# A change to a kernel

A Trainium2 kernel in Tile. Each change is traced through the code before it is run; then its result is given, and at the end why.

## The inputs

From the reference program:

~~~python
D_MODEL = 1024
BATCH = 1
SEQ = 1024
DEPTH = 1
CHUNK = 64
Q_BLOCK = 128
HEAD_DIM = 64
MIX_WIDTH = D_MODEL
A_WIDTH = MIX_WIDTH // 2
B_WIDTH = MIX_WIDTH - A_WIDTH
A_HEADS = A_WIDTH // HEAD_DIM
B_HEADS = B_WIDTH // HEAD_DIM
KV_LATENT = 128
IDX_HEADS = 4
IDX_DIM = 32
TOPK_MAX = 256
NUM_BUCKETS = 32
MAX_DISTANCE = 128
ROPE_BASE = 10000.0
RMS_EPS = 1e-6
GN_EPS = 1e-5
FFN_HIDDEN = ((-(-(8 * D_MODEL) // 3) + 255) // 256) * 256
IN_SIZES = [A_WIDTH, KV_LATENT, IDX_HEADS * IDX_DIM, IDX_DIM, IDX_HEADS,
            B_WIDTH, B_WIDTH, B_WIDTH, B_WIDTH]
IN_WIDTH = sum(IN_SIZES)
IN_OFFSETS = [int(o) for o in np.cumsum(IN_SIZES)[:-1]]
kernel_name = "hybrid_dsa_retention_chunk_causal"
_drawn_inputs = setup_inputs
def setup_inputs(seed: int = 0) -> dict:
    key = jax.random.key(seed)
    ks = jax.random.split(key, 20)
    f32 = jnp.float32
    def nrm(k, shape, fan_in):
        return jax.random.normal(k, shape, f32) * fan_in ** -0.5
    def gain(k, shape):
        return 1.0 + 0.02 * jax.random.normal(k, shape, f32)
    return {
        "x": jax.random.normal(ks[0], (BATCH, SEQ, D_MODEL), f32),
        "norm1_w": gain(ks[1], (DEPTH, D_MODEL)),
        "w_in": nrm(ks[2], (DEPTH, D_MODEL, IN_WIDTH), D_MODEL),
        "q_norm_w": gain(ks[3], (DEPTH, HEAD_DIM)),
        "k_norm_w": gain(ks[4], (DEPTH, HEAD_DIM)),
        "kv_norm_w": gain(ks[5], (DEPTH, KV_LATENT)),
        "w_uk": nrm(ks[6], (DEPTH, KV_LATENT, HEAD_DIM), KV_LATENT),
        "w_uv": nrm(ks[7], (DEPTH, KV_LATENT, HEAD_DIM), KV_LATENT),
        "rel_bias": 0.1 * jax.random.normal(ks[8], (NUM_BUCKETS, A_HEADS), f32),
        "ret_gn_w": gain(ks[9], (DEPTH, B_WIDTH)),
        "ret_gn_b": 0.02 * jax.random.normal(ks[10], (DEPTH, B_WIDTH), f32),
        "w_out": nrm(ks[11], (DEPTH, MIX_WIDTH, D_MODEL), MIX_WIDTH),
        "norm2_w": gain(ks[12], (DEPTH, D_MODEL)),
        "w_gate": nrm(ks[13], (DEPTH, D_MODEL, FFN_HIDDEN), D_MODEL),
        "w_up": nrm(ks[14], (DEPTH, D_MODEL, FFN_HIDDEN), D_MODEL),
        "w_down": nrm(ks[15], (DEPTH, FFN_HIDDEN, D_MODEL), FFN_HIDDEN),
    }
def setup_inputs(seed=0):
    import zlib
    import numpy as np
    out = dict(_drawn_inputs(seed))
    spreads = {}
    factors = {'q_norm_w': 8.0,
     'k_norm_w': 8.0,
     'kv_norm_w': 8.0,
     'rel_bias': 8.0,
     'ret_gn_w': 31.586,
     'ret_gn_b': 29.857,
     'norm2_w': 13.065}
    for name, (base, spread) in spreads.items():
        noise = np.random.default_rng([zlib.crc32(name.encode()), seed]).standard_normal(out[name].shape)
        drawn = base * np.exp(spread * noise) if base else spread * noise
        out[name] = __import__('jax').numpy.asarray(drawn.astype(out[name].dtype))
    for name, factor in factors.items():
        out[name] = (out[name] * factor).astype(out[name].dtype)
    return out
~~~

## The kernel

This version passes the check below.

~~~python
import numpy as np
import concourse.bass as bass
import concourse.tile as tile
from concourse import mybir
F32 = mybir.dt.float32
F32R = mybir.dt.float32r
BF16 = mybir.dt.bfloat16
U32 = mybir.dt.uint32
AF = mybir.ActivationFunctionType
OP = mybir.AluOpType
AX = mybir.AxisListType
PSUM = bass.MemoryType.PSUM
DRAM = bass.MemoryType.DRAM
S, D = 1024, 1024
NB = 8
KT = 8
H = 8
DH = 64
TOPK = 256
FFN = 2816
NH = FFN // 128
RMS_EPS = 1e-6
GN_EPS = 1e-5
C_Q, C_C, C_QB, C_KB, C_VB, C_GB = 0, 512, 804, 1316, 1828, 2340
NEG = -1.0e30
BIG = 3.0e38
def host_constants():
    f = np.float32
    pos = np.arange(S, dtype=np.float64)
    inv = 10000.0 ** (-np.arange(32, dtype=np.float64) / 32)
    ang = (pos.astype(f)[:, None] * inv.astype(f)[None, :]).astype(np.float64)
    cos = np.cos(ang).astype(f).reshape(NB, 128, 32).transpose(1, 0, 2)
    sin = np.sin(ang).astype(f).reshape(NB, 128, 32).transpose(1, 0, 2)
    lg = np.log1p(-(2.0 ** (-5.0 - np.arange(H, dtype=np.float64))))
    dq = np.exp((pos + 1.0)[:, None] * lg[None, :])
    dk = np.exp(-(pos + 1.0)[:, None] * lg[None, :]) * DH ** -0.5
    dec = np.concatenate([dq, dk], axis=1).astype(f).reshape(NB, 128, 16).transpose(1, 0, 2)
    rel = np.arange(384) - 255
    n = np.abs(rel)
    nf = np.maximum(n, 1).astype(f)
    large = 8 + (np.log(nf / f(8)) / f(np.log(16.0)) * f(8)).astype(np.int32)
    bucket = np.where(rel > 0, 16, 0) + np.where(n < 8, n, np.minimum(large, 15))
    bkt = np.zeros((32, 384), f)
    bkt[bucket, np.arange(384)] = 1.0
    bkt[15, :] -= 1.0
    bits = np.tile((np.uint32(1) << np.arange(32, dtype=np.uint32))[None, :], (128, 1))
    eye = np.eye(128, dtype=f)
    eye2 = np.concatenate([np.eye(64, dtype=f), np.eye(64, dtype=f)], axis=0)
    return {
        "cos": np.ascontiguousarray(cos), "sin": np.ascontiguousarray(sin),
        "dec": np.ascontiguousarray(dec), "bkt": bkt, "bits": bits, "eye": eye, "eye2": eye2,
        "causal": np.triu(np.ones((128, 128), f)),
    }
class Layer:
    def __init__(self, tc, a, out, stack):
        self.tc, self.nc, self.a, self.out = tc, tc.nc, a, out
        self.x = a["x"][0]
        self.w_in, self.w_out = a["w_in"][0], a["w_out"][0]
        self.w_gate, self.w_up, self.w_down = a["w_gate"][0], a["w_up"][0], a["w_down"][0]
        pool = lambda n, **k: stack.enter_context(tc.tile_pool(name=n, **k))
        self.per = pool("per", bufs=1)
        self.dr = pool("dr", bufs=1, space=DRAM)
    def pd(self, n=512):
        return self.ps.tile([128, 512], F32, tag="d", name="pd", bufs=self.nd)[:, :n]
    def pt(self, n=512):
        return self.ps.tile([128, 512], F32, tag="t", name="pt", bufs=self.nt)[:, :n]
    def sb(self, shape, dt=F32, tag=None, bufs=1):
        return self.per.tile(shape, dt, tag=tag, name=tag, bufs=bufs)
    def st(self, shape, dt=F32, tag=None, bufs=1):
        return self.stage.tile(shape, dt, tag=tag, name=tag, bufs=bufs)
    def L(self, n):
        return self.st([128, self.lmax], tag="L", bufs=2)[:, :n]
    def small(self, n, tag, dt=F32, bufs=4):
        return self.per.tile([128, n], dt, tag=tag, name=tag, bufs=bufs)
    def constants(self):
        nc, a = self.nc, self.a
        self.n1 = self.sb([128, KT], tag="n1")
        nc.sync.dma_start(self.n1, a["norm1_w"].rearrange("o (k p) -> p (o k)", p=128))
        self.eye = self.sb([128, 128], tag="eye")
        nc.sync.dma_start(self.eye, a["eye"])
        self.dec = self.st([128, NB, 16], tag="dec")
        nc.sync.dma_start(self.dec, a["dec"])
        self.half = self.sb([128, 16], tag="half")
        nc.vector.memset(self.half, -0.5)
    def constants1(self):
        nc, a = self.nc, self.a
        self.kvw = self.sb([128, 1], tag="kvw")
        nc.sync.dma_start(self.kvw, a["kv_norm_w"].rearrange("o p -> p o"))
        self.wukv = self.sb([128, 128], tag="wukv")
        nc.sync.dma_start(self.wukv[:, :64], a["w_uk"][0])
        nc.sync.dma_start(self.wukv[:, 64:], a["w_uv"][0])
        self.kw = self.sb([128, 1], tag="kw")
        self.qw = self.sb([128, 1], tag="qw")
        for s in range(2):
            nc.sync.dma_start(self.kw[64 * s:64 * s + 64], a["k_norm_w"].rearrange("o p -> p o"))
            nc.sync.dma_start(self.qw[64 * s:64 * s + 64], a["q_norm_w"].rearrange("o p -> p o"))
        nc.vector.tensor_scalar(self.qw, self.qw, DH ** -0.5, None, op0=OP.mult)
    def constants2(self):
        nc, a = self.nc, self.a
        self.eye2 = self.sb([128, 64], tag="eye2")
        nc.scalar.dma_start(self.eye2, a["eye2"])
        self.cos = self.st([128, NB, 32], tag="cos")
        self.sin = self.st([128, NB, 32], tag="sin")
        nc.scalar.dma_start(self.cos, a["cos"])
        nc.scalar.dma_start(self.sin, a["sin"])
        self.causal = self.st([128, 128], tag="causal")
        nc.scalar.dma_start(self.causal, a["causal"])
        self.gnw = self.st([128, 512], tag="gnw")
        self.gnb = self.st([128, 512], tag="gnb")
        nc.scalar.dma_start(self.gnw, a["ret_gn_w"].to_broadcast([128, 512]))
        nc.scalar.dma_start(self.gnb, a["ret_gn_b"].to_broadcast([128, 512]))
        self.n2 = self.sb([128, KT], tag="n2")
        nc.scalar.dma_start(self.n2, a["norm2_w"].rearrange("o (k p) -> p (o k)", p=128))
        self.bits = self.sb([128, 32], U32, tag="bits")
        nc.scalar.dma_start(self.bits, a["bits"])
        self.big = self.sb([128, 1], tag="big")
        nc.vector.memset(self.big, BIG)
        self.qmask = self.sb([128, 256], tag="qmask")
        nc.vector.memset(self.qmask, 0.0)
        nc.vector.memset(self.qmask[0:64, 192:256], NEG)
    def bias_tables(self):
        nc, a = self.nc, self.a
        rb = self.sb([32, 8], tag="rb")
        nc.scalar.dma_start(rb, a["rel_bias"])
        bkt = self.sb([128, 512], tag="rl", bufs=2)[:32, :384]
        nc.scalar.dma_start(bkt, a["bkt"])
        yield
        p = self.pt(384)
        nc.tensor.matmul(p[:8], rb, bkt, start=True, stop=True)
        f = self.sb([128, 512], tag="rl", bufs=2)[:8, :384]
        nc.vector.tensor_copy(f, p[:8])
        scr = self.dr.tile([128, 8, 384], F32, name="skew")
        nc.sync.dma_start(scr[:].rearrange("p h c -> h p c"), f[:, None, :].to_broadcast([8, 128, 384]))
        yield
        self.bias = self.sb([128, H, 256], tag="bias")
        full = scr[:]
        nc.sync.dma_start(self.bias, bass.AP(tensor=full.tensor, offset=full.offset + 127,
                                             ap=[[8 * 384 - 1, 128], [384, 8], [1, 256]]))
    def rsqrt(self, out, ssum, n, eps):
        nc = self.nc
        w = ssum.shape[1]
        t = self.small(16, "rq")[:, :w]
        nc.vector.tensor_scalar(t, ssum, 1.0 / n, eps, op0=OP.mult, op1=OP.add)
        nc.gpsimd.tensor_tensor(out, t, self.half[:, :w], op=OP.pow)
    def wpair(self):
        return (self.sb([128, 2336], F32R, tag="whi", bufs=2), self.sb([128, 2336], F32R, tag="wlo", bufs=2))
    def chunk(self, parts, n):
        nc = self.nc
        hi, lo = self.wpair()
        step = 4 if n <= 256 else 2
        hi = hi[:, :KT * n].rearrange("p (k n) -> p k n", n=n)
        lo = lo[:, :KT * n].rearrange("p (k n) -> p k n", n=n)
        for k0 in range(0, KT, step):
            raw = self.sb([128, 1024], tag="wraw", bufs=3)[:, :step * n].rearrange("p (k n) -> p k n", n=n)
            o = 0
            for src, c0, w in parts:
                nc.sync.dma_start(raw[:, :, o:o + w],
                                  src[k0 * 128:(k0 + step) * 128, c0:c0 + w].rearrange("(k p) n -> p k n", p=128))
                o += w
            nc.scalar.activation(hi[:, k0:k0 + step, :], raw, AF.Copy)
            nc.vector.tensor_tensor(lo[:, k0:k0 + step, :], raw, hi[:, k0:k0 + step, :].bitcast(F32), op=OP.subtract)
        return hi, lo
    def chunk_rows(self, src, r0, nr, c0):
        nc = self.nc
        hi, lo = self.wpair()
        hi = hi[:, :2048].rearrange("p (k n) -> p k n", n=512)
        lo = lo[:, :2048].rearrange("p (k n) -> p k n", n=512)
        for k0 in range(0, nr, 2):
            raw = self.sb([128, 1024], tag="wraw", bufs=3).rearrange("p (k n) -> p k n", n=512)
            nc.sync.dma_start(raw, src[r0 + k0 * 128:r0 + (k0 + 2) * 128, c0:c0 + 512].rearrange("(k p) n -> p k n", p=128))
            nc.scalar.activation(hi[:, k0:k0 + 2, :], raw, AF.Copy)
            nc.vector.tensor_tensor(lo[:, k0:k0 + 2, :], raw, hi[:, k0:k0 + 2, :].bitcast(F32), op=OP.subtract)
        return hi, lo
    def transpose_in(self, src, slot, scale):
        nc = self.nc
        for g in range(2):
            p = self.pt()
            for k in range(4):
                nc.tensor.transpose(p[:, k * 128:k * 128 + 128], src[g][:, k * 128:k * 128 + 128], self.eye)
            if scale is None:
                pv = p.rearrange("p (k n) -> p k n", n=128)
                hi = self.Thi[:, 4 * g:4 * g + 4, slot, :]
                nc.scalar.activation(hi, pv, AF.Copy)
                nc.vector.tensor_tensor(self.Tlo[:, 4 * g:4 * g + 4, slot, :], pv, hi.bitcast(F32), op=OP.subtract)
            else:
                for k in range(4):
                    kk = 4 * g + k
                    pk = p[:, k * 128:k * 128 + 128]
                    hi = self.Thi[:, kk, slot, :]
                    nc.scalar.activation(hi, pk, AF.Identity, scale=scale[:, kk:kk + 1])
                    nc.vector.scalar_tensor_tensor(self.Tlo[:, kk, slot, :], pk, scale[:, kk:kk + 1], hi.bitcast(F32),
                                                   op0=OP.mult, op1=OP.subtract)
    def x_load(self, b):
        self.xr[b] = [self.sb([128, 512], tag="mb_", bufs=8) for _ in range(2)]
        for s in range(2):
            self.nc.scalar.dma_start(self.xr[b][s], self.x[b * 128:(b + 1) * 128, 512 * s:512 * s + 512])
    def x_block(self, b):
        nc = self.nc
        xr = self.xr[b]
        self.transpose_in(xr, b % 4, self.n1)
        junk = self.sb([128, 512], BF16, tag="junk", bufs=1)
        ss = self.small(2, "ss2")
        for s in range(2):
            nc.scalar.activation(junk, xr[s], AF.Square, accum_out=ss[:, s:s + 1])
        nc.vector.tensor_tensor(ss[:, 0:1], ss[:, 0:1], ss[:, 1:2], op=OP.add)
        self.rsqrt(self.rstd[:, b:b + 1], ss[:, 0:1], D, RMS_EPS)
        nc.vector.tensor_scalar(self.rsh[:, b:b + 1], self.rstd[:, b:b + 1], 0.5, None, op0=OP.mult)
        nc.vector.tensor_scalar(self.sqk[:, b, :], self.dec[:, b, :], self.rstd[:, b:b + 1], None, op0=OP.mult)
    def token_major(self, p, slot, w):
        nc = self.nc
        hi, lo = w
        for k in range(KT):
            nc.tensor.matmul(p, self.Thi[:, k, slot, :], hi[:, k, :], start=(k == 0), stop=False)
            nc.tensor.matmul(p, self.Thi[:, k, slot, :], lo[:, k, :], start=False, stop=False)
            nc.tensor.matmul(p, self.Tlo[:, k, slot, :], hi[:, k, :], start=False, stop=(k == KT - 1))
            self.tick(0.33)
    def post_idx(self, b, p):
        nc = self.nc
        ci = self.st([128, 292], tag="ci", bufs=2)
        nc.scalar.activation(ci, p, AF.Identity, scale=self.rstd[:, b:b + 1])
        nc.vector.tensor_scalar(self.iw[:, b, :], ci[:, 288:292], 0.5, None, op0=OP.mult)
        if b >= 2:
            self.iq[b] = self.sb([128, 128], tag="iq", bufs=4)
            nc.vector.tensor_copy(self.iq[b], ci[:, 128:256])
        self.go("ret", self.keys(b, ci))
    def keys(self, b, ci):
        nc = self.nc
        junk = self.sb([128, 512], BF16, tag="junk", bufs=1)
        ss = self.small(2, "ssc")
        rc = self.small(2, "rc")
        nc.scalar.activation(junk[:, :128], ci[:, :128], AF.Square, accum_out=ss[:, 0:1])
        self.rsqrt(rc[:, 0:1], ss[:, 0:1], 128, RMS_EPS)
        pc = self.pt(128)
        nc.tensor.transpose(pc, ci[:, 0:128], self.eye)
        ct = self.st([128, 128], tag="ct", bufs=2)
        nc.scalar.activation(ct, pc, AF.Identity, scale=self.kvw)
        yield
        pk = self.pt(128)
        nc.tensor.matmul(pk, ct, self.wukv, start=True, stop=True)
        kv = self.st([128, 128], tag="kv", bufs=1)
        nc.scalar.activation(kv, pk, AF.Identity, scale=rc[:, 0:1])
        nc.scalar.activation(junk[:, :64], kv[:, :64], AF.Square, accum_out=ss[:, 1:2])
        self.rsqrt(rc[:, 1:2], ss[:, 1:2], DH, RMS_EPS)
        nc.vector.tensor_copy(self.V[:, b, 0:64], kv[:, 64:])
        nc.vector.tensor_tensor(self.V[:, b, 64:], kv[:, 64:], self.V[:, b, 0:64].bitcast(F32), op=OP.subtract)
        kn = self.st([128, 256], tag="kn", bufs=1)
        nc.vector.tensor_scalar(kn[:, :128].rearrange("p (r d) -> p r d", d=64),
                                kv[:, None, :64].to_broadcast([128, 2, 64]), rc[:, 1:2], None, op0=OP.mult)
        nc.vector.tensor_copy(kn[:, 128:].rearrange("p (r d) -> p r d", d=32),
                              ci[:, None, 256:288].to_broadcast([128, 4, 32]))
        yield
        yield
        ptr = self.pt(256)
        nc.tensor.transpose(ptr[:, 0:128], kn[:, 0:128], self.eye)
        nc.tensor.transpose(ptr[:, 128:256], kn[:, 128:256], self.eye)
        c = slice(b * 128, b * 128 + 128)
        nc.scalar.activation(self.kkhi[:, c], ptr[:, 0:128], AF.Identity, scale=self.kw)
        nc.vector.scalar_tensor_tensor(self.kklo[:, c], ptr[:, 0:128], self.kw, self.kkhi[:, c].bitcast(F32),
                                       op0=OP.mult, op1=OP.subtract)
        nc.scalar.activation(self.ikT[:, c], ptr[:, 128:256], AF.Copy)
        nc.vector.tensor_tensor(self.ikT[64:128, c], ptr[64:128, 128:256], self.ikT[64:128, c].bitcast(F32),
                                op=OP.subtract)
        self.keyed = b
        yield
    def post_q(self, b, c, p):
        nc = self.nc
        if c == 0:
            self.q[b] = self.sb([128, 512], tag="q", bufs=4)
        q = self.q[b][:, c * 256:(c + 1) * 256]
        nc.scalar.activation(q, p, AF.Identity, scale=self.rstd[:, b:b + 1])
        sq = self.st([128, 256], tag="t1", bufs=2)
        nc.scalar.activation(sq, q, AF.Square)
        ss = self.small(4, "ssq")
        nc.vector.tensor_reduce(ss, sq.rearrange("p (h d) -> p h d", d=DH), axis=AX.X, op=OP.add)
        self.rsqrt(self.rq[:, b, 4 * c:4 * c + 4], ss, DH, RMS_EPS)
    def post_qk(self, b, pr, p):
        nc = self.nc
        z = self.st([128, 256], tag="zqk", bufs=2)
        for u in range(4):
            col = (0 if u < 2 else 8) + 2 * pr + (u % 2)
            nc.scalar.activation(z[:, u * 64:u * 64 + 64], p[:, u * 64:u * 64 + 64], AF.Identity,
                                 scale=self.sqk[:, b, col:col + 1])
        z4 = z.rearrange("p (u s d) -> p u s d", s=2, d=32)
        t = self.st([128, 256], tag="t1", bufs=2)
        t4 = t.rearrange("p (u s d) -> p u s d", s=2, d=32)
        r = self.st([128, 256], tag="rqk", bufs=5)
        r4 = r.rearrange("p (u s d) -> p u s d", s=2, d=32)
        cb = self.cos[:, b, None, None, :].to_broadcast([128, 4, 2, 32])
        sbc = self.sin[:, b, None, :].to_broadcast([128, 4, 32])
        nc.vector.tensor_tensor(t4[:, :, 0, :], z4[:, :, 1, :], sbc, op=OP.mult)
        nc.vector.tensor_tensor(t4[:, :, 1, :], z4[:, :, 0, :], sbc, op=OP.mult)
        nc.vector.tensor_tensor(z4, z4, cb, op=OP.mult)
        nc.vector.tensor_tensor(r4[:, :, 0, :], z4[:, :, 0, :], t4[:, :, 0, :], op=OP.subtract)
        nc.vector.tensor_tensor(r4[:, :, 1, :], z4[:, :, 1, :], t4[:, :, 1, :], op=OP.add)
        self.rqk[b] = r
    def post_vg(self, b, pr, p):
        nc = self.nc
        v = self.st([128, 128], tag="v", bufs=3)
        nc.scalar.activation(v, p[:, :128], AF.Identity, scale=self.rstd[:, b:b + 1])
        gs = self.st([128, 128], tag="gs", bufs=3)
        nc.scalar.activation(gs, p[:, 128:256], AF.Tanh, scale=self.rsh[:, b:b + 1])
        nc.vector.scalar_tensor_tensor(gs, gs, 1.0, p[:, 128:256], op0=OP.add, op1=OP.mult)
        self.go("ret", self.retention(b, pr, self.rqk[b], v, gs))
    def retention(self, b, pr, r, v, sg):
        nc = self.nc
        pq = self.pt(256)
        nc.tensor.transpose(pq[:, 0:128], r[:, 0:128], self.eye)
        nc.tensor.transpose(pq[:, 128:256], r[:, 128:256], self.eye)
        qk = self.st([128, 256], tag="qkT", bufs=2)
        nc.scalar.activation(qk, pq, AF.Copy)
        yield
        sm = self.st([128, 256], tag="sm", bufs=2)
        for s in range(2):
            h = slice(64 * s, 64 * s + 64)
            pss = self.pt(128)
            nc.tensor.matmul(pss, qk[h, 128:256], qk[h, 0:128], start=True, stop=True)
            nc.vector.tensor_tensor(sm[:, 128 * s:128 * s + 128], pss, self.causal, op=OP.mult)
        yield
        py = self.pt(256)
        st = self.state[:, pr, :]
        if b < NB - 1:
            nc.tensor.matmul(py[:, 128:256], r[:, 128:256], v, start=True, stop=True)
        if b:
            nc.tensor.matmul(py[:, 0:128], qk[:, 0:128], st, start=True, stop=False)
        for s in range(2):
            h = slice(64 * s, 64 * s + 64)
            nc.tensor.matmul(py[:, h], sm[:, 128 * s:128 * s + 128], v[:, h], start=(b == 0), stop=(b == 0 or s == 1))
        if b < NB - 1:
            for s in range(2):
                h = slice(64 * s, 64 * s + 64)
                nc.vector.tensor_tensor(st[h, h], py[h, 128 + 64 * s:192 + 64 * s], st[h, h], op=OP.add)
        bn = self.small(12, "bn")
        mv = self.small(4, "mv")
        rg = self.small(2, "rg")
        for s in range(2):
            nc.vector.bn_stats(bn[:, 6 * s:6 * s + 6], py[:, 64 * s:64 * s + 64])
            nc.vector.bn_aggr(mv[:, 2 * s:2 * s + 2], bn[:, 6 * s:6 * s + 6])
        self.rsqrt(rg, mv.rearrange("p (s t) -> p s t", t=2)[:, :, 1], 1, GN_EPS)
        nm = self.small(2, "gm")
        nc.vector.scalar_tensor_tensor(nm, mv.rearrange("p (s t) -> p s t", t=2)[:, :, 0], -1.0, rg, op0=OP.mult, op1=OP.mult)
        if pr == 0:
            self.mb[b] = self.mtile("mb", b)
        c = slice(128 * pr, 128 * pr + 128)
        y = self.mb[b][:, c]
        for s in range(2):
            h = slice(64 * s, 64 * s + 64)
            nc.scalar.activation(y[:, h], py[:, h], AF.Identity, scale=rg[:, s:s + 1], bias=nm[:, s:s + 1])
        nc.vector.tensor_tensor(y, y, self.gnw[:, c], op=OP.mult)
        nc.vector.tensor_tensor(y, y, self.gnb[:, c], op=OP.add)
        nc.vector.scalar_tensor_tensor(y, y, self.rsh[:, b:b + 1], sg, op0=OP.mult, op1=OP.mult)
        yield
    def scores(self, b):
        nc = self.nc
        n = (b + 1) * 128
        while self.keyed < b:
            yield
        dup = self.sb([128, 512], tag="rl", bufs=2)
        nc.vector.tensor_copy(dup.rearrange("p (h r d) -> p h r d", r=4, d=32),
                              self.iq[b].rearrange("p (h d) -> p h d", d=32)[:, :, None, :].to_broadcast([128, 4, 4, 32]))
        yield
        pq = self.pt()
        for h in range(4):
            nc.tensor.transpose(pq[:, h * 128:h * 128 + 128], dup[:, h * 128:h * 128 + 128], self.eye)
        iqT = self.sb([128, 512], F32R, tag="iqT", bufs=1)
        nc.scalar.activation(iqT, pq, AF.Copy)
        for r0 in (32, 96):
            r = slice(r0, r0 + 32)
            nc.vector.tensor_tensor(iqT[r], pq[r], iqT[r].bitcast(F32), op=OP.subtract)
        yield
        yield
        sc = self.st([128, n if b < 4 else 1024], tag=f"sc{b}" if b < 4 else "sc", bufs=1 if b < 4 else 2)[:, :n]
        self.sc[b] = sc
        for c0 in range(0, n, 512):
            w = min(512, n - c0)
            for h in range(4):
                p = self.pt(w)
                nc.tensor.matmul(p, iqT[:, h * 128:h * 128 + 128], self.ikT[:, c0:c0 + w], start=True, stop=True)
                rl = self.sb([128, 512], tag="rl", bufs=2)[:, :w]
                nc.scalar.activation(rl, p, AF.Relu, scale=32 ** -0.5)
                s = sc[:, c0:c0 + w]
                if h == 0:
                    nc.vector.tensor_scalar(s, rl, self.iw[:, b, 0:1], 0.0, op0=OP.mult, op1=OP.add)
                else:
                    nc.vector.scalar_tensor_tensor(s, rl, self.iw[:, b, h:h + 1], s, op0=OP.mult, op1=OP.add)
                yield
        nc.vector.memset(sc[0:64, n - 64:n], -BIG)
    def topk(self, bs):
        nc = self.nc
        nb = len(bs)
        junk = self.st([128, self.lmax], BF16, tag="jd", bufs=1)
        m = self.small(2, "tm", U32, bufs=1)[:, :nb]
        cd = self.small(2, "tc", U32, bufs=1)[:, :nb]
        cnt = self.small(2, "tn", bufs=1)[:, :nb]
        acc = self.small(2, "ta", bufs=1)[:, :nb]
        thr = self.small(2, "tt", bufs=1)[:, :nb]
        nc.vector.memset(m, 0x7FFFFFFF)
        for i, b in enumerate(bs):
            n = (b + 1) * 128
            nc.vector.memset(thr[:, i:i + 1], float(2 * TOPK - n))
            nc.vector.tensor_scalar(junk[:, :n], self.sc[b], 0.0, 0.0, op0=OP.is_ge, op1=OP.add,
                                    accum_out=cnt[:, i:i + 1])
        nc.vector.tensor_scalar(acc, cnt, TOPK - 0.5, None, op0=OP.is_ge)
        nc.vector.copy_predicated(m, acc.bitcast(U32), self.bits[:, 31:32].to_broadcast([128, nb]))
        yield
        for bit in range(30, -1, -1):
            nc.vector.tensor_tensor(cd, m, self.bits[:, bit:bit + 1].to_broadcast([128, nb]), op=OP.bitwise_xor)
            for i, b in enumerate(bs):
                nc.scalar.activation(junk[:, :(b + 1) * 128], self.sc[b], AF.Sign, bias=cd[:, i:i + 1].bitcast(F32),
                                     accum_out=cnt[:, i:i + 1])
            nc.vector.tensor_tensor(acc, cnt, thr, op=OP.is_ge)
            nc.vector.copy_predicated(m, acc.bitcast(U32), cd)
            yield
        t = self.small(2, "tv", bufs=1)[:, :nb]
        nx = self.small(2, "tx", bufs=1)[:, :nb]
        ex = self.small(2, "te", bufs=1)[:, :nb]
        nc.vector.tensor_scalar(t, m.bitcast(F32), -1.0, None, op0=OP.mult)
        nc.vector.tensor_tensor(nx, t, m.bitcast(F32), op=OP.max)
        nc.vector.scalar_tensor_tensor(nx, nx, 2.0 ** -24 * (1.0 + 2.0 ** -10), t, op0=OP.mult, op1=OP.add)
        for i, b in enumerate(bs):
            nc.vector.tensor_scalar(junk[:, :(b + 1) * 128], self.sc[b], t[:, i:i + 1], 0.0, op0=OP.is_gt, op1=OP.add,
                                    accum_out=cnt[:, i:i + 1])
        nc.vector.tensor_scalar(acc, cnt, TOPK - 0.5, None, op0=OP.is_ge)
        nc.vector.copy_predicated(t, acc.bitcast(U32), nx)
        yield
        for i, b in enumerate(bs):
            n = (b + 1) * 128
            ti = t[:, i:i + 1]
            eq = junk[:, :n]
            nc.vector.tensor_scalar(eq, self.sc[b], ti, None, op0=OP.is_equal)
            c = self.L(n)
            nc.vector.tensor_tensor_scan(c, eq, eq, 0.0, op0=OP.add, op1=OP.max)
            nc.vector.scalar_tensor_tensor(ex[:, i:i + 1], acc[:, i:i + 1], c[:, n - 1:n], cnt[:, i:i + 1],
                                           op0=OP.mult, op1=OP.subtract)
            nc.vector.tensor_scalar(ex[:, i:i + 1], ex[:, i:i + 1], float(TOPK), None, op0=OP.add)
            nc.vector.scalar_tensor_tensor(c, c, ex[:, i:i + 1], eq, op0=OP.is_le, op1=OP.mult)
            nc.vector.scalar_tensor_tensor(c, self.sc[b], ti, c, op0=OP.is_gt, op1=OP.add)
            nc.vector.tensor_scalar(self.sc[b], c, -NEG, NEG, op0=OP.mult, op1=OP.add)
            yield
    def attention(self, b):
        nc = self.nc
        n = (b + 1) * 128
        near = min(n, 256)
        far = n - near
        while b >= 2 and b not in self.selected:
            yield
        qT = self.sb([128, 1024], F32R, tag="qT", bufs=1)
        for g in range(2):
            qd = self.L(512)
            nc.vector.tensor_tensor(qd.rearrange("p (h r d) -> p h r d", r=2, d=DH),
                                    self.q[b][:, 256 * g:256 * g + 256].rearrange("p (h d) -> p h d", d=DH)[:, :, None, :]
                                    .to_broadcast([128, 4, 2, DH]),
                                    self.rq[:, b, 4 * g:4 * g + 4, None, None].to_broadcast([128, 4, 2, DH]), op=OP.mult)
            yield
            p = self.pt()
            for h in range(4):
                nc.tensor.transpose(p[:, h * 128:h * 128 + 128], qd[:, h * 128:h * 128 + 128], self.eye)
            dst = qT[:, g * 512:g * 512 + 512]
            nc.scalar.activation(dst, p, AF.Identity, scale=self.qw)
            nc.vector.scalar_tensor_tensor(dst[64:128], p[64:128], self.qw[64:128], dst[64:128].bitcast(F32),
                                           op0=OP.mult, op1=OP.subtract)
        yield
        mask = self.sc[b][:, far:n] if b >= 2 else self.qmask[:, 256 - n:]
        nm = self.small(16, "nm", bufs=2)
        sums = self.small(8, "sums", bufs=2)
        rec = self.small(8, "rec", bufs=2)
        for hp in range(H // 2):
            mb = self.sb([128, 2, 256], tag="mb", bufs=1)[:, :, :near]
            nc.vector.tensor_tensor(mb, self.bias[:, 2 * hp:2 * hp + 2, 256 - near:],
                                    mask[:, None, :].to_broadcast([128, 2, near]), op=OP.add)
            Ls = []
            for s in range(2):
                h = 2 * hp + s
                pl = self.ps.tile([128, self.lmax], F32, tag="l", name="pl", bufs=1)[:, :n]
                for c0 in range(0, n, 512):
                    w = min(512, n - c0)
                    for i, kk in enumerate((self.kkhi, self.kklo)):
                        nc.tensor.matmul(pl[:, c0:c0 + w], qT[:, h * 128:h * 128 + 128], kk[:, c0:c0 + w],
                                         start=(i == 0), stop=(i == 1))
                L = self.L(n)
                init = self.big
                if far:
                    nc.vector.tensor_tensor_reduce(out=L[:, :far], in0=pl[:, :far], in1=self.sc[b][:, :far], scale=-1.0,
                                                   scalar=init, op0=OP.add, op1=OP.min, accum_out=nm[:, h:h + 1])
                    init = nm[:, h:h + 1]
                nc.vector.tensor_tensor_reduce(out=L[:, far:n], in0=pl[:, far:n], in1=mb[:, s, :], scale=-1.0,
                                               scalar=init, op0=OP.add, op1=OP.min, accum_out=nm[:, 8 + h:9 + h])
                nc.scalar.activation(L, L, AF.Exp, bias=nm[:, 8 + h:9 + h], scale=-1.0, accum_out=sums[:, h:h + 1])
                Ls.append(L)
                yield
            yield
            pa = self.ps.tile([128, 512], F32, tag="t", name="pa", bufs=self.nt)[:, :256]
            todo = None
            for j0 in range(0, b + 1, 2):
                nj = min(2, b + 1 - j0)
                p = self.pt(nj * 256)
                for j in range(nj):
                    for s in range(2):
                        nc.tensor.transpose(p[:, (2 * j + s) * 128:(2 * j + s + 1) * 128],
                                            Ls[s][:, (j0 + j) * 128:(j0 + j + 1) * 128], self.eye)
                ph = self.sb([128, 512], F32R, tag="ph", bufs=2)[:, :nj * 256]
                plo = self.sb([128, 512], F32R, tag="plo", bufs=2)[:, :nj * 256]
                nc.scalar.activation(ph, p, AF.Copy)
                nc.vector.tensor_tensor(plo, p, ph.bitcast(F32), op=OP.subtract)
                if todo:
                    self.pv(b, pa, *todo)
                todo = (j0, nj, ph, plo)
                yield
            self.pv(b, pa, *todo)
            oT = self.sb([128, 256], tag="oT", bufs=1)
            nc.scalar.activation(oT, pa, AF.Copy)
            yield
            po = self.pt(128)
            for s in range(2):
                nc.tensor.matmul(po[:, 64 * s:64 * s + 64], oT[:, 128 * s:128 * s + 128], self.eye2, start=True, stop=True)
            hs = slice(2 * hp, 2 * hp + 2)
            nc.vector.reciprocal(rec[:, hs], sums[:, hs])
            nc.vector.tensor_tensor(self.ma[b][:, 128 * hp:128 * hp + 128].rearrange("p (h d) -> p h d", d=DH),
                                    po.rearrange("p (h d) -> p h d", d=DH),
                                    rec[:, hs][:, :, None].to_broadcast([128, 2, DH]), op=OP.mult)
        self.done.add(b)
    def pv(self, b, pa, j0, nj, ph, plo):
        for j in range(nj):
            for i, pp in enumerate((ph, plo)):
                self.nc.tensor.matmul(pa, self.V[:, j0 + j, :], pp[:, j * 256:j * 256 + 256],
                                      start=(j0 + j == 0 and i == 0), stop=(j0 + j == b and i == 1))
    def select(self, bs):
        for b in bs:
            while b >= 6 and b - 2 not in self.done:
                yield
            yield from self.scores(b)
        yield from self.topk(bs)
        self.selected.update(bs)
    def go(self, name, gen):
        self.threads[name][1].append(gen)
    def tick(self, us):
        for th in self.threads.values():
            th[2] = min(th[2] + us * th[0], 1.0)
            while th[2] >= 1.0 and th[1]:
                th[2] -= 1.0
                self.step(th)
    def step(self, th):
        while th[1]:
            if next(th[1][0], "end") != "end":
                return
            th[1].pop(0)
    def drain(self, *names):
        while any(self.threads[n][1] for n in names):
            for n in names:
                self.step(self.threads[n])
    def plan(self):
        gu = lambda j: lambda: self.chunk([(self.w_gate, 128 * j, 128), (self.w_up, 128 * j, 128)], 256)
        col = lambda parts, n: lambda: self.chunk(parts, n)
        row = lambda r, g, c: lambda: self.chunk_rows(self.w_down, 128 * r, g, 512 * c)
        for half in range(2):
            for kind, parts, n in self.in_plan(half):
                yield col(parts, n)
        for half in range(2):
            for c in range(4):
                yield col([(self.w_out, 256 * c, 256)], 256)
            for j0, g in self.groups:
                for j in range(g):
                    yield gu(j0 + j)
                for c in range(2):
                    yield row(j0, g, c)
    def weights(self):
        if self.wnext is None:
            self.wnext = next(self.wplan)()
        w = self.wnext
        f = next(self.wplan, None)
        self.wnext = f() if f else None
        return w
    def in_plan(self, half):
        plan = [("idx", [(self.w_in, C_C, 292)], 292)]
        plan += [(("q", c), [(self.w_in, 256 * c, 256)], 256) for c in range(2)]
        for pr in range(4):
            o = 128 * pr
            plan.append((("qk", pr), [(self.w_in, C_QB + o, 128), (self.w_in, C_KB + o, 128)], 256))
            plan.append((("vg", pr), [(self.w_in, C_VB + o, 128), (self.w_in, C_GB + o, 128)], 256))
        return [plan[0]] + plan[3:] + plan[1:3] if half else plan
    def in_proj(self, half, hook, start):
        bs = [4 * half + i for i in range(4)]
        plan = self.in_plan(half)
        for i, (kind, _, n) in enumerate(plan):
            if i == 0 and half == 0:
                self.x_block(0)
            w = self.weights()
            if i == 0 and half == 0:
                self.constants1()
            if i == len(plan) - 1 and half == 0:
                for b in range(4, NB):
                    self.x_load(b)
            for b in bs:
                if i == 0 and half == 0 and b < 3:
                    self.x_block(b + 1)
                p = self.pd(n)
                self.token_major(p, b % 4, w)
                if i == len(plan) - 1:
                    hook(b)
                if kind == "idx":
                    self.post_idx(b, p)
                elif kind[0] == "q":
                    self.post_q(b, kind[1], p)
                elif kind[0] == "qk":
                    self.post_qk(b, kind[1], p)
                else:
                    self.post_vg(b, kind[1], p)
            if i in start:
                start[i]()
    def out_prep(self, b):
        nc = self.nc
        self.transpose_in([self.ma[b], self.mb[b]], b % 4, None)
        self.x1[b] = [self.mtile("ma", b), self.mtile("mb", b)]
        for s in range(2):
            nc.sync.dma_start(self.x1[b][s], self.x[b * 128:(b + 1) * 128, 512 * s:512 * s + 512])
    def out_proj(self, half):
        nc = self.nc
        bs = [4 * half + i for i in range(4)]
        late = []
        for c in range(4):
            w = self.weights()
            for b in bs:
                p = self.pd(256)
                self.token_major(p, b % 4, w)
                xs = self.x1[b][c // 2][:, 256 * (c % 2):256 * (c % 2) + 256]
                nc.vector.tensor_tensor(xs, p, xs, op=OP.add)
                if c == 3:
                    late.append(self.norm2(b))
                    if b % 4 in (1, 2, 3):
                        late.pop(0)()
        return late
    def norm2(self, b):
        nc = self.nc
        x1 = self.x1[b]
        junk = self.sb([128, 512], BF16, tag="junk", bufs=1)
        ss = self.small(2, "ss2")
        rs = self.small(1, "rs2")
        for s in range(2):
            nc.scalar.activation(junk[:, :512], x1[s], AF.Square, accum_out=ss[:, s:s + 1])
        nc.vector.tensor_tensor(ss[:, 0:1], ss[:, 0:1], ss[:, 1:2], op=OP.add)
        self.rsqrt(rs, ss[:, 0:1], D, RMS_EPS)
        xn = self.sb([128, 1024], tag="wraw", bufs=3)
        for s in range(2):
            nc.vector.tensor_scalar(xn[:, 512 * s:512 * s + 512], x1[s], rs, None, op0=OP.mult)
        return lambda: self.transpose_in([xn[:, :512], xn[:, 512:]], b % 4, self.n2)
    def ffn(self, half, late, last):
        nc = self.nc
        for j0, g in self.groups:
            hh = self.st([128, 4, 512], F32R, tag="hh", bufs=1)
            hl = self.st([128, 4, 512], F32R, tag="hl", bufs=1)
            for j in range(g):
                hi, lo = self.weights()
                ps = [self.pd(), self.pd()]
                for t0, t1 in ((0, 2), (2, 4)) if j0 + j == 0 else ((0, 4),):
                    if t0 == 2:
                        late.pop(0)()
                    for u in range(2):
                        c = slice(128 * u, 128 * u + 128)
                        p = ps[u][:, 128 * t0:128 * t1]
                        for k in range(KT):
                            nc.tensor.matmul(p, hi[:, k, c], self.Thi[:, k, t0:t1, :], start=(k == 0), stop=False)
                            nc.tensor.matmul(p, hi[:, k, c], self.Tlo[:, k, t0:t1, :], start=False, stop=False)
                            nc.tensor.matmul(p, lo[:, k, c], self.Thi[:, k, t0:t1, :], start=False, stop=(k == KT - 1))
                            self.tick(0.16 * (t1 - t0))
                th = self.sb([128, 512], tag="rl", bufs=2)
                nc.scalar.activation(th, ps[0], AF.Tanh, scale=0.5)
                nc.vector.scalar_tensor_tensor(th, th, 1.0, ps[0], op0=OP.add, op1=OP.mult)
                nc.vector.tensor_tensor(th, th, ps[1], op=OP.mult)
                nc.scalar.activation(hh[:, j, :], th, AF.Copy, scale=0.5)
                nc.vector.scalar_tensor_tensor(hl[:, j, :], th, 0.5, hh[:, j, :].bitcast(F32), op0=OP.mult, op1=OP.subtract)
            if j0 == self.groups[-1][0]:
                last()
            for c in range(2):
                hi, lo = self.weights()
                for t0 in (0, 2):
                    ps = [self.pd(), self.pd()]
                    for js in (range(g - 1), range(g - 1, g)):
                        for i in range(2):
                            ts = slice(128 * (t0 + i), 128 * (t0 + i) + 128)
                            for j in js:
                                nc.tensor.matmul(ps[i], hh[:, j, ts], hi[:, j, :], start=(j == 0), stop=False)
                                nc.tensor.matmul(ps[i], hh[:, j, ts], lo[:, j, :], start=False, stop=False)
                                nc.tensor.matmul(ps[i], hl[:, j, ts], hi[:, j, :], start=False, stop=(j == g - 1))
                                self.tick(0.65)
                    for i in range(2):
                        b = 4 * half + t0 + i
                        xs = self.x1[b][c]
                        nc.vector.tensor_tensor(xs, ps[i], xs, op=OP.add)
                        if j0 == self.groups[-1][0]:
                            nc.scalar.dma_start(self.out[0, b * 128:(b + 1) * 128, 512 * c:512 * c + 512], xs)
    def rates(self, **r):
        for k, v in r.items():
            self.threads[k][0] = v
    def run(self):
        nc = self.nc
        self.Thi = self.sb([128, KT, 4, 128], F32R, tag="Thi")
        self.Tlo = self.sb([128, KT, 4, 128], F32R, tag="Tlo")
        self.rstd = self.sb([128, NB], tag="rstd")
        self.rsh = self.sb([128, NB], tag="rsh")
        self.iw = self.sb([128, NB, 4], tag="iw")
        self.rq = self.sb([128, NB, 8], tag="rq8")
        self.V = self.sb([128, NB, 128], F32R, tag="V")
        self.kkhi = self.sb([128, 1024], F32R, tag="kkhi")
        self.kklo = self.sb([128, 1024], F32R, tag="kklo")
        self.ikT = self.sb([128, 1024], F32R, tag="ikT")
        self.q, self.sc, self.ma, self.mb, self.rqk, self.iq, self.x1 = {}, {}, {}, {}, {}, {}, {}
        self.xr = {}
        self.threads = {n: [0.0, [], 0.0] for n in ("ret", "sel", "att")}
        self.groups = [(0, 4), (4, 4), (8, 4), (12, 4), (16, 4), (20, 2)]
        self.selected, self.done, self.keyed = set(), set(), -1
        self.wplan, self.wnext = self.plan(), None
        self.body()
    def body(self):
        nc = self.nc
        with self.tc.tile_pool(name="s12", bufs=1, reuse_waits="tile") as self.stage, \
                self.tc.tile_pool(name="p12", bufs=1, space=PSUM, reuse_waits="tile") as self.ps:
            self.nd, self.nt = 2, 5
            self.state = self.st([128, 4, 128], tag="state")
            nc.vector.memset(self.state, 0.0)
            self.sqk = self.st([128, NB, 16], tag="sqk")
            self.lmax = 512
            self.x_load(0)
            self.constants()
            for b in range(1, 4):
                self.x_load(b)
            for b in range(4):
                self.ma[b] = self.mtile("ma", b)
            self.rates(ret=1.0, sel=0.5, att=0.6)
            def begin():
                self.go("sel", self.select([2, 3]))
                for b in range(4):
                    self.go("att", self.attention(b))
            self.in_proj(0, lambda b: self.x_block(b + 4), {0: lambda: (self.constants2(), self.go("ret", self.bias_tables())), 2: begin})
            self.in_proj(1, lambda b: (self.drain("ret", "sel", "att"), self.out_prep(b - 4)), {})
        with self.tc.tile_pool(name="s34", bufs=1, reuse_waits="tile") as self.stage, \
                self.tc.tile_pool(name="p34", bufs=1, space=PSUM, reuse_waits="tile") as self.ps:
            self.nd, self.nt = 3, 3
            self.lmax = 1024
            for b in range(4, NB):
                self.ma[b] = self.mtile("ma", b)
                self.go("sel", self.select([b]))
                self.go("att", self.attention(b))
            self.rates(sel=1.0, att=0.5)
            late = self.out_proj(0)
            self.ffn(0, late, lambda: (self.drain("sel", "att"), [self.out_prep(b) for b in range(4, NB)]))
            late = self.out_proj(1)
            self.ffn(1, late, lambda: None)
    def mtile(self, kind, b):
        if kind == "mb":
            return self.sb([128, 512], tag="mb_", bufs=8)
        if b < 4:
            return self.sb([128, 512], tag="maA", bufs=4)
        return self.st([128, 512], tag="maB", bufs=4)
_INS = ["x", "norm1_w", "w_in", "q_norm_w", "k_norm_w", "kv_norm_w", "w_uk", "w_uv", "rel_bias",
        "ret_gn_w", "ret_gn_b", "w_out", "norm2_w", "w_gate", "w_up", "w_down"]
def build(tc, a, out):
    from contextlib import ExitStack
    with ExitStack() as stack:
        Layer(tc, a, out, stack).run()
def kernel(**inputs):
    import concourse.bacc as bacc
    from concourse.bass_utils import run_bass_kernel_spmd
    nc = bacc.Bacc("TRN2", target_bir_lowering=False, num_devices=1)
    arrays, a = {}, {}
    host = {n: np.ascontiguousarray(inputs[n]) for n in _INS}
    host.update(host_constants())
    for name, v in host.items():
        arrays[f"in_{name}_dram"] = v
        a[name] = nc.dram_tensor(f"in_{name}_dram", v.shape, mybir.dt.from_np(v.dtype), kind="ExternalInput").ap()
    out = nc.dram_tensor("out_0_dram", (1, S, D), F32, kind="ExternalOutput").ap()
    with tile.TileContext(nc) as tc:
        build(tc, a, out)
    r = run_bass_kernel_spmd(nc, [arrays], core_ids=[0])
    return r.results[0]["out_0_dram"]
~~~

## The check

Each version is built for the chip and then run in the instruction-level simulator with its race detector on. The run must end, and the outputs must be finite and agree with the reference within bounds. A version can fail by a data race, a semaphore race, a deadlock, NaN or inf, wrong values, a read of memory that it has not written, or a refusal by the build. The simulator fills memory that was never written with NaN and refuses most reads of bytes that still belong to an earlier tile. Tile gives a tile its slot at its first write; tiles of one tag take their slots in the order in which the code first writes them, while other ready work may be reordered; a deadlock over slots is found when the kernel is built.

## Change 1, to the kernel above

~~~diff
--- before.py
+++ after.py
@@ -70,6 +70,8 @@
         return self.stage.tile(shape, dt, tag=tag, name=tag, bufs=bufs)
     def L(self, n):
         return self.st([128, self.lmax], tag="L", bufs=2)[:, :n]
+    def junk(self):
+        return self.sb([128, 1024], BF16, tag="junk")
     def small(self, n, tag, dt=F32, bufs=4):
         return self.per.tile([128, n], dt, tag=tag, name=tag, bufs=bufs)
     def constants(self):
@@ -115,9 +117,6 @@
         nc.scalar.dma_start(self.bits, a["bits"])
         self.big = self.sb([128, 1], tag="big")
         nc.vector.memset(self.big, BIG)
-        self.qmask = self.sb([128, 256], tag="qmask")
-        nc.vector.memset(self.qmask, 0.0)
-        nc.vector.memset(self.qmask[0:64, 192:256], NEG)
     def bias_tables(self):
         nc, a = self.nc, self.a
         rb = self.sb([32, 8], tag="rb")
@@ -198,7 +197,7 @@
         nc = self.nc
         xr = self.xr[b]
         self.transpose_in(xr, b % 4, self.n1)
-        junk = self.sb([128, 512], BF16, tag="junk", bufs=1)
+        junk = self.junk()[:, :512]
         ss = self.small(2, "ss2")
         for s in range(2):
             nc.scalar.activation(junk, xr[s], AF.Square, accum_out=ss[:, s:s + 1])
@@ -225,7 +224,7 @@
         self.go("ret", self.keys(b, ci))
     def keys(self, b, ci):
         nc = self.nc
-        junk = self.sb([128, 512], BF16, tag="junk", bufs=1)
+        junk = self.junk()[:, :512]
         ss = self.small(2, "ssc")
         rc = self.small(2, "rc")
         nc.scalar.activation(junk[:, :128], ci[:, :128], AF.Square, accum_out=ss[:, 0:1])
@@ -336,7 +335,7 @@
             nc.vector.bn_stats(bn[:, 6 * s:6 * s + 6], py[:, 64 * s:64 * s + 64])
             nc.vector.bn_aggr(mv[:, 2 * s:2 * s + 2], bn[:, 6 * s:6 * s + 6])
         self.rsqrt(rg, mv.rearrange("p (s t) -> p s t", t=2)[:, :, 1], 1, GN_EPS)
-        nm = self.small(2, "gm")
+        nm = self.small(2, "gm", bufs=2)
         nc.vector.scalar_tensor_tensor(nm, mv.rearrange("p (s t) -> p s t", t=2)[:, :, 0], -1.0, rg, op0=OP.mult, op1=OP.mult)
         if pr == 0:
             self.mb[b] = self.mtile("mb", b)
@@ -368,7 +367,7 @@
             nc.vector.tensor_tensor(iqT[r], pq[r], iqT[r].bitcast(F32), op=OP.subtract)
         yield
         yield
-        sc = self.st([128, n if b < 4 else 1024], tag=f"sc{b}" if b < 4 else "sc", bufs=1 if b < 4 else 2)[:, :n]
+        sc = self.sb([128, 1024], tag="sc", bufs=2)[:, :n]
         self.sc[b] = sc
         for c0 in range(0, n, 512):
             w = min(512, n - c0)
@@ -387,13 +386,13 @@
     def topk(self, bs):
         nc = self.nc
         nb = len(bs)
-        junk = self.st([128, self.lmax], BF16, tag="jd", bufs=1)
         m = self.small(2, "tm", U32, bufs=1)[:, :nb]
         cd = self.small(2, "tc", U32, bufs=1)[:, :nb]
         cnt = self.small(2, "tn", bufs=1)[:, :nb]
         acc = self.small(2, "ta", bufs=1)[:, :nb]
         thr = self.small(2, "tt", bufs=1)[:, :nb]
         nc.vector.memset(m, 0x7FFFFFFF)
+        junk = self.junk()
         for i, b in enumerate(bs):
             n = (b + 1) * 128
             nc.vector.memset(thr[:, i:i + 1], float(2 * TOPK - n))
@@ -404,6 +403,7 @@
         yield
         for bit in range(30, -1, -1):
             nc.vector.tensor_tensor(cd, m, self.bits[:, bit:bit + 1].to_broadcast([128, nb]), op=OP.bitwise_xor)
+            junk = self.junk()
             for i, b in enumerate(bs):
                 nc.scalar.activation(junk[:, :(b + 1) * 128], self.sc[b], AF.Sign, bias=cd[:, i:i + 1].bitcast(F32),
                                      accum_out=cnt[:, i:i + 1])
@@ -416,6 +416,7 @@
         nc.vector.tensor_scalar(t, m.bitcast(F32), -1.0, None, op0=OP.mult)
         nc.vector.tensor_tensor(nx, t, m.bitcast(F32), op=OP.max)
         nc.vector.scalar_tensor_tensor(nx, nx, 2.0 ** -24 * (1.0 + 2.0 ** -10), t, op0=OP.mult, op1=OP.add)
+        junk = self.junk()
         for i, b in enumerate(bs):
             nc.vector.tensor_scalar(junk[:, :(b + 1) * 128], self.sc[b], t[:, i:i + 1], 0.0, op0=OP.is_gt, op1=OP.add,
                                     accum_out=cnt[:, i:i + 1])
@@ -425,7 +426,7 @@
         for i, b in enumerate(bs):
             n = (b + 1) * 128
             ti = t[:, i:i + 1]
-            eq = junk[:, :n]
+            eq = self.junk()[:, :n]
             nc.vector.tensor_scalar(eq, self.sc[b], ti, None, op0=OP.is_equal)
             c = self.L(n)
             nc.vector.tensor_tensor_scan(c, eq, eq, 0.0, op0=OP.add, op1=OP.max)
@@ -459,14 +460,17 @@
             nc.vector.scalar_tensor_tensor(dst[64:128], p[64:128], self.qw[64:128], dst[64:128].bitcast(F32),
                                            op0=OP.mult, op1=OP.subtract)
         yield
-        mask = self.sc[b][:, far:n] if b >= 2 else self.qmask[:, 256 - n:]
         nm = self.small(16, "nm", bufs=2)
         sums = self.small(8, "sums", bufs=2)
         rec = self.small(8, "rec", bufs=2)
         for hp in range(H // 2):
             mb = self.sb([128, 2, 256], tag="mb", bufs=1)[:, :, :near]
-            nc.vector.tensor_tensor(mb, self.bias[:, 2 * hp:2 * hp + 2, 256 - near:],
-                                    mask[:, None, :].to_broadcast([128, 2, near]), op=OP.add)
+            bias = self.bias[:, 2 * hp:2 * hp + 2, 256 - near:]
+            if b >= 2:
+                nc.vector.tensor_tensor(mb, bias, self.sc[b][:, None, far:n].to_broadcast([128, 2, near]), op=OP.add)
+            else:
+                nc.vector.tensor_copy(mb, bias)
+                nc.vector.memset(mb[0:64, :, near - 64:], NEG)
             Ls = []
             for s in range(2):
                 h = 2 * hp + s
@@ -631,9 +635,9 @@
     def norm2(self, b):
         nc = self.nc
         x1 = self.x1[b]
-        junk = self.sb([128, 512], BF16, tag="junk", bufs=1)
+        junk = self.junk()[:, :512]
         ss = self.small(2, "ss2")
-        rs = self.small(1, "rs2")
+        rs = self.small(1, "rs2", bufs=2)
         for s in range(2):
             nc.scalar.activation(junk[:, :512], x1[s], AF.Square, accum_out=ss[:, s:s + 1])
         nc.vector.tensor_tensor(ss[:, 0:1], ss[:, 0:1], ss[:, 1:2], op=OP.add)
~~~

### Trace

1. The hunks, in order.
 - New method `junk()`: tag "junk", [128, 1024] BF16, one slot in `per`, 2048 bytes instead of 1024.
 - `qmask` goes, with its two memsets.
 - `x_block`, `keys` and `norm2` take junk from the method.
 - Tags "gm" and "rs2" go from 4 slots to 2.
 - `sc` moves from the stage pools to `per`, tag "sc", 2 slots of 4096 bytes.
 - `topk` drops tag "jd" and takes a new junk tile for the first count, for each bit, for the `is_gt` count and for each `eq`.
 - `attention` builds `mb` from sc when b >= 2, otherwise by copy and memset.

2. Names and shapes. No attribute `self.junk` is assigned, so the method is not hidden. The widest use is n = 1024 at b = 7, which fits. Slices `[:, :512]`, then `[:, :128]`, stay inside. BF16 junk holds only flags, signs or discarded squares, as before.

3. The masks for b < 2. At b = 0, near = 128, so `mb[0:64, :, near - 64:]` is columns 64:128. The old `qmask[:, 128:256]` held NEG at columns 64:128 of that slice. At b = 1, near = 256 and the range is 192:256 in both. The old value was bias - 1e30, the new one exactly -1e30, and both give exp = 0. The copy writes all of `mb` before the memset, both on VectorE into SBUF. For b >= 2, `self.sc[b][:, None, far:n]` is the old view in one index.

4. Space, since `per` grows: sc adds 8192, junk 1024, and qmask removes 1024. Large `per` tags in bytes: rl 4096, bias 8192, whi and wlo 37376, wraw 12288, mb_ 16384, junk 2048, iq 2048, q 8192, iqT 2048, qT 4096, mb 2048, ph and plo 8192, oT 1024, Thi and Tlo 32768, V, kkhi, kklo and ikT 16384, maA 8192, sc 8192. These make 173568. Eye, wukv and eye2 add 1280, then bits, iw, rq8, rq and bn 960, then other small tiles 840: 176648. Rounding each small slot to 32 bytes adds 984: 177632.

5. Stage s12: dec 512, state 2048, sqk 512, cos and sin 2048, causal 512, gnw and gnb 4096, ci 2368, ct 1024, kv 512, kn 1024, t1 2048, zqk 2048, rqk 5120, v and gs 3072, qkT and sm 4096, L 4096, giving 35136. The total is 212768. The Trainium skill (SBUF) gives 224 KiB less 16 KiB, about 208 KiB, or 212992. That fits by a thin margin. The "gm" and "rs2" trims save 128 bytes under that rounding. Any reserve of the builder beyond the 16 KiB is not printed. Stage s34 has hh, hl, L and maB at 8192 each, 32768, below s12.

6. Slots of sc. Blocks 2 and 3 take both. Block 4 needs block 2's slot; `drain("ret", "sel", "att")` in half 1 has emitted all of attention(2) and attention(3) before s34. Block 5 takes block 3's slot. `scores(6)` waits in Python for 4 in `done`, `scores(7)` for 5, so each release precedes the new tile in the code. Each region is first written by `h == 0` before it is read.

7. Does `keys` hold junk across a yield? Yes: `junk[:, :128]` is written in step one, `junk[:, :64]` in step two. With `tick(0.33)`, ret steps every 4 ticks, sel every 7 and att every 6. Counting from `begin`, half 0 ends at tick 256. Keys 4 to 7 run at about ticks 280 to 344, while topk([2, 3]) is still in its bit loop or just ending. So a topk junk tile J2 can be first written in the code between the two writes of keys' J1, and J2 waits for J1.

8. Can keys' second write need J2? It needs kv, from pk, ct and rc[0], all made from ci and J1's first use. Its PSUM tag "t" must follow earlier "t" tiles in the code. Topk writes none, and att takes at most one step in the 4-tick gap. An attention step that writes L does not then write a "t" tile depending on that L. Other ready work may be reordered past the blocked Sign, so J1 is released and J2 proceeds. This closes.

9. Does the final part of topk close a cycle through L? `eq` now holds the junk slot while `c = self.L(n)` may wait for attention's L tiles. In phase one, attention(0) and attention(1) have 23 yields each, ending by tick 277. Sel has 49 yields: 14 for scores and 35 for topk, with the `eq` steps at ticks 330 and 337. The L slots are free then. Attention(2) begins only after tick 344 and writes its "t" tile a step later, after keys' step two if one was pending. Closed.

10. The same question in s34: `norm2` takes junk and then leads to a "t" tile in `transpose_in`. If `eq` waited on attention's L, whose transposes lie later in tag "t", a cycle would form. Out_proj(0) has 128 ticks and sel steps every 4, so 32 steps. `scores(4)` has 3 + 8 = 11 yields, so at norm2 (ticks 104 to 128) topk(4) is in bit steps and attention(4) has not begun. In ffn(0), where topk(5) overlaps attention(4), only topk uses junk; `late` merely transposes an xn made earlier. Before out_proj(1), `drain("sel", "att")` empties both threads. No cycle.

11. `x_block`'s junk: its two Squares come with no yield between them, and its transposes come before them. Its wait for a Sign tile has no return path. `nm` in retention and `rs` in norm2 are written and read in one step, so two slots can only delay.

12. Dependencies between junk users on ScalarE and VectorE are tracked per tile by slot release, and junk is read only as `eq`, after being written in full to n.

13. Forecast: values are unchanged and every slot wait drains. The riskiest access is keys' second junk write after a topk tile of the same tag; it closes because kv and pk depend on nothing from topk. What remains is the thin space margin, which on the printed figures fits.

Verdict before the run: it passes the check (chance of passing: 77 in 100).

### Result

The version passed the check.

## Why change 1 passed

A near version deadlocked:

~~~text
DeadlockException: Deadlock detected!
Tile mb__2769 (needed by I-2771, InstDMACopy from kernel.py::193) is waiting for a slot of tag 'mb_' (without tag= or offset=, a tile's tag is its name) of pool 'per' (bufs=8); all of that tag's slots are held by mb__1198, mb__1309, mb__1427, mb__1536, mb__2761, mb__2762, mb__2765, mb__2766.
Tile junk_2838 (needed by I-2840, InstActivation from kernel.py::201) is waiting for a slot of tag 'junk' (without tag= or offset=, a tile's tag is its name) of pool 'per' (bufs=1); all of that tag's slots are held by junk_1647.
[cut]
~~~

From that version to this one (the hunks that bear on the fault; 4 others are left out):

~~~diff
--- before.py
+++ after.py
@@ -385,5 +387,4 @@
         nc = self.nc
         nb = len(bs)
-        junk = self.sb([128, 1024], BF16, tag="junk", bufs=1)
         m = self.small(2, "tm", U32, bufs=1)[:, :nb]
         cd = self.small(2, "tc", U32, bufs=1)[:, :nb]
@@ -392,4 +393,5 @@
         thr = self.small(2, "tt", bufs=1)[:, :nb]
         nc.vector.memset(m, 0x7FFFFFFF)
+        junk = self.junk()
         for i, b in enumerate(bs):
             n = (b + 1) * 128
@@ -402,4 +404,5 @@
         for bit in range(30, -1, -1):
             nc.vector.tensor_tensor(cd, m, self.bits[:, bit:bit + 1].to_broadcast([128, nb]), op=OP.bitwise_xor)
+            junk = self.junk()
             for i, b in enumerate(bs):
                 nc.scalar.activation(junk[:, :(b + 1) * 128], self.sc[b], AF.Sign, bias=cd[:, i:i + 1].bitcast(F32),
@@ -414,4 +417,5 @@
         nc.vector.tensor_tensor(nx, t, m.bitcast(F32), op=OP.max)
         nc.vector.scalar_tensor_tensor(nx, nx, 2.0 ** -24 * (1.0 + 2.0 ** -10), t, op0=OP.mult, op1=OP.add)
+        junk = self.junk()
         for i, b in enumerate(bs):
             nc.vector.tensor_scalar(junk[:, :(b + 1) * 128], self.sc[b], t[:, i:i + 1], 0.0, op0=OP.is_gt, op1=OP.add,
@@ -423,5 +427,5 @@
             n = (b + 1) * 128
             ti = t[:, i:i + 1]
-            eq = junk[:, :n]
+            eq = self.junk()[:, :n]
             nc.vector.tensor_scalar(eq, self.sc[b], ti, None, op0=OP.is_equal)
             c = self.L(n)
~~~

The weakest place is the single "junk" slot shared by `topk` and `x_block`. By the trace's tick rates, `topk([2, 3])` is in its bit loop when the last item of `in_proj(0)` calls `x_block(4)` to `x_block(7)`. What keeps it right is that no `topk` junk tile taken before `x_block` is held until `eq`: with `junk = self.junk()` inside `for bit in range(30, -1, -1)`, each tile dies after one bit's Sign passes, so `x_block` waits only for work already written. `eq = self.junk()[:, :n]` likewise takes its tile later in the code.

The near version took one tile at the top of `topk` and kept it until `eq`. Its message has `junk_2838` waiting on `junk_1647`, and `mb__2769` waiting on a full "mb_" tag.

Likely cycle, since the message is cut and does not name owners:
- `x_load(6)` needs a slot of `xr[4]`.
- `xr[4]` is freed only by the Squares of `x_block(4)`, which need junk.
- `topk` frees junk only after its scan into `self.L(n)`.
- That L tile follows those of `attention(1)`, whose "t" tiles follow the ones `x_block(6)` writes from the missing load.

The deciding rule, slots given at first write and in code order within a tag, is the stated Tile rule; the message shows the held slots.

On a chip. No chip run of this version is shown, and a pass in the simulator leaves that open.

The trace in hindsight. The forecast was right. Step 11 decided it: "Its wait for a Sign tile has no return path" is true because each Sign tile lasts one bit. It did not name the fresh `self.junk()` calls between `x_block` and `eq` as the cause, nor the "mb_" slots that `x_load` needs, so the closest risk was closed in one line. The recounts agree: 173568, 177632, 35136 and 212768 bytes, 23 and 49 yields, and `eq` at ticks 330 and 337, since stored credit lets the first step run at tick 1. Step 5 rested on a guess about the builder's reserve; the pass settles that the pools fit. It also settles the doubts over slot cycles in steps 7 to 10.

To carry over. When scratch tiles from interleaved generators are merged into one single-slot tag, check whether any tile is held across a `yield`, and follow what its last user needs through the other tags, including loads queued for slots.
